# A change to a kernel

A Trainium2 kernel in raw Bass. Each change is traced through the code before it is run; then its result is given, and at the end why.

## The inputs

From the reference program:

~~~python
D_MODEL = 1024
BATCH = 1
SEQ = 256
DEPTH = 1
A_HEADS = 8
A_HEAD_DIM = 64
A_WIDTH = A_HEADS * A_HEAD_DIM
MOBA_BLOCK = 256
MOBA_TOPK = 3
MOBA_QCHUNK = 128
M_HEADS = 4
M_HEAD_DIM = 128
M_WIDTH = M_HEADS * M_HEAD_DIM
M_CONV = 4
M_CHUNK = 64
N_EXPERTS = 32
TOP_K = 4
D_FF = 1024
SWIGLU_LIMIT = 7.0
SWIGLU_ALPHA = 1.702
MOE_BLOCK = 256
ROPE_THETA = 10000.0
EPS = 1e-6
NEG = -1e30
IN_SIZES = (A_WIDTH, A_WIDTH, A_WIDTH, M_WIDTH, M_WIDTH, M_WIDTH, M_WIDTH, M_HEADS, M_HEADS, D_MODEL, D_MODEL)
IN_SPLITS = tuple(sum(IN_SIZES[:i + 1]) for i in range(len(IN_SIZES) - 1))
IN_COLS = sum(IN_SIZES)
kernel_name = 'hybrid_moba_mlstm_moe_block'
_drawn_inputs = setup_inputs
def setup_inputs(seed: int = 0) -> dict:
    key = jax.random.key(seed)
    ks = jax.random.split(key, 18)
    f32 = jnp.float32
    L = DEPTH
    def nrm(k, shape, scale):
        return jax.random.normal(k, shape, f32) * scale
    return {
        'x': nrm(ks[0], (BATCH, SEQ, D_MODEL), 1.0),
        'norm_mix_w': 1.0 + nrm(ks[1], (L, D_MODEL), 0.02),
        'w_in': nrm(ks[2], (L, D_MODEL, IN_COLS), D_MODEL ** -0.5),
        'm_conv_w': nrm(ks[3], (L, M_CONV, 2 * M_WIDTH), M_CONV ** -0.5),
        'm_conv_b': nrm(ks[4], (L, 2 * M_WIDTH), 0.01),
        'm_gate_bias': jnp.concatenate([nrm(ks[5], (L, M_HEADS), 0.1),
                                        3.0 + 3.0 * jax.random.uniform(ks[6], (L, M_HEADS), f32)], axis=-1),
        'm_head_norm_w': 1.0 + nrm(ks[7], (L, M_WIDTH), 0.02),
        'w_branch': nrm(ks[8], (L, A_WIDTH + M_WIDTH, D_MODEL), A_WIDTH ** -0.5),
        'w_out': nrm(ks[9], (L, D_MODEL, D_MODEL), D_MODEL ** -0.5),
        'norm_ffn_w': 1.0 + nrm(ks[10], (L, D_MODEL), 0.02),
        'w_router': nrm(ks[11], (L, D_MODEL, N_EXPERTS), D_MODEL ** -0.5),
        'b_router': nrm(ks[12], (L, N_EXPERTS), 0.01),
        'w_mlp1': nrm(ks[13], (L, N_EXPERTS, D_MODEL, 2 * D_FF), D_MODEL ** -0.5),
        'b_mlp1': nrm(ks[14], (L, N_EXPERTS, 2 * D_FF), 0.01),
        'w_mlp2': nrm(ks[15], (L, N_EXPERTS, D_FF, D_MODEL), D_FF ** -0.5),
        'b_mlp2': nrm(ks[16], (L, N_EXPERTS, D_MODEL), 0.01),
        'norm_final_w': 1.0 + nrm(ks[17], (D_MODEL,), 0.02),
    }
def setup_inputs(seed=0):
    import zlib
    import numpy as np
    out = dict(_drawn_inputs(seed))
    spreads = {}
    factors = {'m_conv_b': 3.531,
     'm_head_norm_w': 2.82,
     'b_mlp1': 8.0,
     'b_mlp2': 8.0,
     'norm_final_w': 2.869}
    for name, (base, spread) in spreads.items():
        noise = np.random.default_rng([zlib.crc32(name.encode()), seed]).standard_normal(out[name].shape)
        drawn = base * np.exp(spread * noise) if base else spread * noise
        out[name] = __import__('jax').numpy.asarray(drawn.astype(out[name].dtype))
    for name, factor in factors.items():
        out[name] = (out[name] * factor).astype(out[name].dtype)
    return out
~~~

## The kernel

This version passes the check below. Parts that the changes do not touch are left out, as marked.

~~~python
from contextlib import ExitStack
import numpy as np
import concourse.bass as bass
# ... lines 4 to 9 stand in the diff
AX = mybir.AxisListType.X
P = 128
S = 256
TT = S // P
D = 1024
KB = D // P
AH, ADH = 8, 64
MH, MDH = 4, 128
AW = AH * ADH
MW = MH * MDH
CONV = 4
E = 32
TOPK = 4
FF = 1024
C = 64
# ... lines 25 to 30 stand in the diff
O_MI = 3 * AW + 4 * MW
O_G = O_MI + 2 * MH
SLICES = ["mq", "mk", "mv", "aq", "ak", "av", "mo", "ga0", "ga1", "gm0", "gm1"]
# ... lines 34 to 39 left out
Q_OUT = Q_BRANCH + 4
Q_MOE = Q_OUT + 4
ITEMS = E + S * TOPK // C
PER_EXPERT = 12
# ... lines 44 to 46 left out
SLOTS = [(q + MIX_RING - 1) % MIX_RING for q in range(Q_MOE - 1)] + [MIX_RING]
SLOTS += list(range(MIX_RING + 1, RING)) + SLOTS[Q_BRANCH:Q_MOE]
assert sorted(SLOTS[Q_MOE:]) == list(range(RING))
# ... lines 50 to 58 stand in the diff
    c[:, K_ID:K_ID + P] = np.eye(P)
    inv = np.float32(10000.0) ** (-np.arange(0, ADH, 2, dtype=np.float32) / np.float32(ADH))
    for t in range(TT):
        ang = (p + P * t).astype(np.float32)[:, None] * inv[None, :].astype(np.float32)
        c[:, K_COS + ADH * t:K_COS + ADH * (t + 1)] = np.tile(np.cos(ang), 2)
        c[:, K_SIN + 32 * t:K_SIN + 32 * (t + 1)] = np.sin(ang)
    c[:, K_MASK:K_MASK + P] = np.where(p[None, :] <= p[:, None], 0.0, NEG)
    c[:, K_MASKT:K_MASKT + P] = np.where(p[:, None] <= p[None, :], 0.0, NEG)
    c[:, K_LOWER:K_LOWER + P] = p[:, None] < p[None, :]
    c[:, K_ONES:K_ONES + P] = 1.0
# ... lines 69 to 74 stand in the diff
def build(nc, x, norm_mix_w, w_in, m_conv_w, m_conv_b, m_gate_bias, m_head_norm_w, w_branch, w_out,
          norm_ffn_w, w_router, b_router, w_mlp1, b_mlp1, w_mlp2, b_mlp2, norm_final_w, table, out):
    with ExitStack() as ctx:
        def sb(name, shape, dt=F32):
            return ctx.enter_context(nc.sbuf_tensor(name, shape, dt))
        def sem(name):
            return ctx.enter_context(nc.semaphore(name))
        base = -(-nc.sbuf_base // 32) * 32
        ring = sb("ring", [P, RING, SLOT])
        cst = sb("cst", [P, K_END])
# ... lines 85 to 97 left out
        wr = sb("wr", [P, KB, E])
        brt = sb("brt", [P, E])
        st = sb("st", [P, 16])
        pre_at = -(-nc.sbuf_base // 32) * 32
        pre = sb("pre", [P, 2 * MH, S + 3])
# ... lines 103 to 115 left out
        sgm = sb("sgm", [P, TT, D])
        hm_at = -(-nc.sbuf_base // 32) * 32
# ... lines 118 to 131 left out
        wffn = smo[:, :, :].rearrange("p t n -> p (t n)")
        wfin = wm[:, :, :, :].rearrange("p h b s -> p (h b s)")[:, 0:D]
# ... lines 134 to 140 stand in the diff
        ylo = (yalo, ymlo)
        ohi = [nc.alloc_sbuf_tensor_at(f"out_hi{j}", [P, 2, D], F32R, offset=at)
               for j, at in enumerate((gr_at, qk_at, mqk_at, vaug_at))]
# ... lines 144 to 149 left out
        mx8 = sb("mx8", [P, TT, 16])
        pos = sb("pos", [P, TT, E + 1])
        gate = sb("gate", [P, TT, E + 1])
        cnt = sb("cnt", [1, 5, E])
# ... lines 154 to 169 stand in the diff
        B = [ctx.enter_context(nc.psum_tensor(f"bank{i}", [P, N], F32)) for i in range(8)]
        s_wffn = sem("norm_ffn_w_in")
        s_x, s_cst, s_rows = sem("x_in"), sem("constants_in"), sem("rows_in")
        s_small, s_small2, s_wr = sem("small_in"), sem("late_small_in"), sem("router_in")
        landed = [sem(f"slot{i}_landed") for i in range(RING)]
        slots_used = sem("slots_used")
        hi_ready, hi_used, lo_ready = sem("w_hi_ready"), sem("w_hi_used"), sem("w_lo_ready")
# ... lines 177 to 183 stand in the diff
        rows_turned, cols_ready = sem("rows_turned"), sem("cols_ready")
        xT_turned, xT_even, xT_odd = sem("xT_turned"), sem("xT_even"), sem("xT_odd")
# ... lines 186 to 199 left out
        branched, gated_br, merged = sem("branched"), sem("gated_branch"), sem("merged")
        mg_turned, mgT_ready, mixed, resid = sem("merged_turned"), sem("mergedT_ready"), sem("mixed"), sem("resid")
        logits_done, router = sem("logits_done"), sem("router")
        rexp = sem("router_exp")
        opened, gated_zero, yw_zero, b2_in, lgT_ready = (sem("opened"), sem("gated_zero"), sem("y_zero"), sem("b_mlp2_in"),
# ... lines 205 to 217 stand in the diff
        logit_sum = sem("logit_sum")
        zeros = sem("zeros")
        warmed, neg_top, chosen, gates_ready = sem("warmed"), sem("neg_top"), sem("chosen"), sem("gates_ready")
        out_sem = sem("out_stored")
        ident = cst[:, K_ID:K_ID + P]
        ones = cst[:, K_ONES:K_ONES + P]
        def wcol(i):
            return cols[:, i:i + 1]
        NORM_MIX, NORM_FFN, CONV_W, CONV_B, HEAD_W = 0, 8, 16, 48, 56
# ... lines 227 to 243 left out
        def _(sp):
            for t in range(TT):
                sp.dma_start(xs[:, t, :], x[0, t * P:(t + 1) * P, :]).then_inc(s_x, 16)
            sp.dma_start(cst[:, K_ID:K_ID + P], table[:, K_ID:K_ID + P]).then_inc(s_ident, 16)
# ... lines 248 to 253 stand in the diff
                src = w_in2[k0:k0 + HALF * P, c:c + N].rearrange("(k p) n -> p k n", p=P)
                sp.dma_start(raw(u), src).then_inc(landed[slot_of(u)], 16)
            for q0, w in ((Q_BRANCH, w_branch2), (Q_OUT, w_out2)):
                for j in range(4):
                    sp.wait_ge(slots_used, min(q0 + j - MIX_RING + 1, Q_BRANCH))
                    dst = ring[:, slot_of(q0 + j), :].rearrange("p (b n) -> p b n", b=2)
                    src = w[2 * P * j:2 * P * (j + 1), :].rearrange("(b p) n -> p b n", p=P)
                    sp.dma_start(dst, src).then_inc(landed[slot_of(q0 + j)], 16)
            def expert(e, freed):
                for i, at in enumerate(PAIRS):
                    sp.wait_ge(slots_used, freed(2 * i + 1))
# ... lines 265 to 272 left out
                    sp.dma_start(dst, src).then_inc(landed[at], 16)
            expert(0, lambda k: (Q_OUT, Q_OUT, Q_MOE)[k // 4])
            sp.wait_ge(tabled, 1)
            with sp.Fori(1, E) as e:
                before = sp.value_load(first_item[0:1, bass.ds(e, 1)], min_val=1, max_val=ITEMS - 1)
                expert(e, lambda k: before * PER_EXPERT + (Q_MOE - PER_EXPERT + k + 1))
            sp.wait_ge(out_sem, 16 * TT)
        @block.gpsimd
        def _(pool):
            pool.memset(warm[:, 1:2], 1.0).then_inc(pads, 1)
            pool.memset(pre[:, :, 0:3], 0.0).then_inc(pads, 1)
# ... lines 284 to 303 stand in the diff
            act.dma_start(rows[8:16, :], norm_ffn_w[0].rearrange("(a b) -> a b", b=P)).then_inc(s_rows, 16)
            act.dma_start(rows[16:48, :], m_conv_w[0].rearrange("j (a b) -> (j a) b", b=P)).then_inc(s_rows, 16)
# ... lines 306 to 309 left out
            for g in range(2):
                act.dma_start(gbias[:, g:g + 1], m_gate_bias[0, g * MH:(g + 1) * MH].rearrange("(h a) -> h a", a=1))\
# ... lines 312 to 319 stand in the diff
                          .then_inc(sumsq, 1)
                    act.wait_ge(meansq, TT * i + t + 1)
                    nc.scalar.activation(st[:, 4 + t:5 + t], st[:, 2 + t:3 + t], ACT.Sqrt).then_inc(root, 1)
            def take(name, outs, func=ACT.Copy):
                n = SLICES.index(name)
                act.wait_ge(slots_used, 2 * n + 2)
# ... lines 326 to 331 left out
            def split(*units):
                for u in units:
# ... lines 334 to 337 left out
                    nc.scalar.activation(hi_flat(u), ring[:, slot_of(u), :], ACT.Copy).then_inc(hi_ready, 1)
# ... lines 339 to 343 left out
            for k in (2, 3, 6, 7):
                act.wait_ge(xT_turned, k // 2 + 1)
                nc.scalar.activation(xhi[:, k, :], B[4 + k // 2][:, (k % 2) * S:(k % 2 + 1) * S], ACT.Copy,
                                     scale=wcol(NORM_MIX + k)).then_inc(xh_odd, 1)
# ... lines 348 to 350 left out
            nc.scalar.activation(wgh[:, :, 0:2 * 32].rearrange("p k (g m) -> p k g m", g=2)[:, :, :, 0:MH],
                                 wgate[:, :, :].rearrange("p k (g m) -> p k g m", g=2), ACT.Copy).then_inc(gate_hi, 1)
            split(2, 3)
            act.wait_ge(grow, 4)
            nc.scalar.activation(gr[:, 3, :], gr[:, 2, :], ACT.Exp, scale=-1.0).then_inc(gexp, 1)
# ... lines 356 to 358 left out
            def first_tap(g):
                act.wait_ge(taken["mk" if g else "mq"], 2)
                act.wait_ge(pads, 3)
                for b in range(MH * g, MH * (g + 1)):
                    nc.scalar.activation(mqk[:, b, :], pre[:, b, CONV - 1:CONV - 1 + S], ACT.Identity,
                                         scale=wcol(CONV_W + 2 * MH * (CONV - 1) + b), bias=wcol(CONV_B + b))\
# ... lines 365 to 407 left out
            def take_pT(h):
# ... lines 409 to 411 left out
                nc.scalar.activation(pt[:, h % 4, :], B[4 + h % 4][:, 0:3 * P], ACT.Copy).then_inc(pT_ready, 1)
# ... lines 413 to 436 left out
            act.dma_start(wffn, norm_ffn_w[0:1, :].broadcast_to([P, D])).then_inc(s_wffn, 16)
            act.wait_ge(apv, 4)
            act.dma_start(wfin, norm_final_w.rearrange("(a d) -> a d", a=1).broadcast_to([P, D]))\
               .then_inc(s_small2, 16)
            for t in range(TT):
                for b in range(2):
# ... lines 443 to 450 stand in the diff
                                     B[5 + 2 * t][:, :].rearrange("p (k s) -> p k s", k=4), ACT.Copy).then_inc(xT_odd, 1)
            preload(ACT.Exp)
# ... lines 453 to 455 left out
            def take_xg(ready):
                act.wait_ge(gath, ready)
                nc.scalar.activation(xg.rearrange("p (s q) -> p s q", s=ROWS),
                                     B[6][:, :].rearrange("p (q s) -> p s q", s=ROWS), ACT.Copy).then_inc(xg_out, 1)
# ... lines 460 to 473 stand in the diff
                act.wait_ge(normed, t + 1)
                act.dma_start(out[0, t * P:(t + 1) * P, :], xn[:, t, :]).then_inc(out_sem, 16)
        @block.tensor
        def _(pe):
            mm = nc.tensor.matmul
            def keep_warm(n, table):
                for _ in range(n):
                    mm(B[7][:, 0:S], table[:, 0:P], table[:, 0:S], start=True, stop=True)
            def turn():
                pe.wait_ge(xn_ready, TT)
                for k in range(KB):
# ... lines 485 to 496 left out
            def project(n, between=None):
                if n >= 2:
                    pe.wait_ge(taken[SLICES[n - 2]], 2)
                for u in (2 * n, 2 * n + 1):
# ... lines 501 to 529 left out
                    last.then_inc(slots_used, 1)
# ... lines 531 to 536 left out
            nc.tensor.transpose(B[0][:, 0:60], rows[:, :], ident[0:60, 0:60]).then_inc(rows_turned, 1)
# ... lines 538 to 646 left out
            def turn_merged(t):
                for k in range(KB):
                    if k % 4 == 0:
                        pe.wait_ge(merged, 2 * t + k // 4 + 1)
# ... lines 651 to 654 left out
            for c in range(2 * TT):
# ... lines 656 to 680 left out
                else:
                    last.then_inc(slots_used, 4)
            for c in range(2 * TT):
# ... lines 684 to 688 left out
                for part in range(3):
# ... lines 690 to 693 left out
                    for k in range(KB):
# ... lines 695 to 702 left out
                        last = mm(B[(c + 2) % 4][:, :], y[:, k, :], w[:, k % 2, n * N:(n + 1) * N],
                                  start=(part == 0 and k == 0), stop=(part == 2 and k == KB - 1))
                if c < 2 * TT - 1:
                    last.then_inc(mixed, 1)
                else:
                    last.then_inc(slots_used, 4)
                if c == 0:
                    turn_merged(1)
            keep_warm(8, cst)
            turn_tile(1)
            pe.wait_ge(s_wr, 16 * 2)
            pe.wait_ge(xT_even, 2)
            pe.wait_ge(xT_odd, 2)
            for a in range(2):
                for j in range(4):
                    last = mm(B[4][j * E:(j + 1) * E, 0:S], wr[:, 2 * j + a, :], xnT[:, 2 * j + a, :],
                              start=(a == 0), stop=(a == 1), skip_group_check=True)
            last.then_inc(logits_done, 1)
            pe.wait_ge(lgT_ready, 1)
            for t in range(TT):
                last = nc.tensor.transpose(B[5][:, t * P:(t + 1) * P], lgT[:, t * P:(t + 1) * P], ident)
            last.then_inc(logits_done, 1)
            keep_warm(3, cst)
            pe.wait_ge(chosen, 1)
            sel = [lg[:, t, 1, :] for t in range(TT)]
            lower = cst[:, K_LOWER:K_LOWER + P]
            mm(B[4][0:1, 0:E], ones[:, 0:1], sel[0], start=True, stop=False)
            mm(B[4][0:1, 0:E], ones[:, 0:1], sel[1], start=False, stop=True).then_inc(counted, 1)
            mm(B[6][:, 0:E], lower, sel[0], start=True, stop=True)
            mm(B[6][:, E:2 * E], lower, sel[1], start=True, stop=False)
            mm(B[6][:, E:2 * E], ones, sel[0], start=False, stop=True).then_inc(ranked, 1)
            def gather(ready):
                pe.wait_ge(onehot, ready)
                for t in range(TT):
                    for g in range(2):
# ... lines 738 to 787 stand in the diff
                        for g in range(2):
                            last = mm(B[4 + u][g * C:(g + 1) * C, :], xgT[:, k % 4, k // 4, :],
                                      ring[:, q, u * FF + g * N:u * FF + (g + 1) * N],
                                      start=False, stop=(k == KB - 1), skip_group_check=True)
                    if k % 2:
                        last.then_inc(slots_used, 2)
                scatter(scat)
                gather(2 * i + 4)
                pe.wait_ge(act_ready, i + 1)
                for j in range(4):
                    last = nc.tensor.transpose(B[7 if j < 2 else 4][:, (j % 2) * P:(j % 2 + 1) * P],
                                               actv[:, j * P:(j + 1) * P], ident)
                    if j == 1:
# ... lines 801 to 807 stand in the diff
                    q = PAIRS[4 + h]
                    pe.wait_ge(landed[q], e * 16 + 16 * (loads_before(Q_MOE + KB + 2 * h) + 1))
                    for j in range(4):
                        for g in range(2):
                            last = mm(B[7][g * C:(g + 1) * C, :], actT[:, j, h * C:(h + 1) * C],
                                      ring[:, q + j // 2, (j % 2) * D + g * N:(j % 2) * D + (g + 1) * N],
# ... lines 814 to 820 stand in the diff
        @block.vector
        def _(dve):
            v = nc.vector
            def norm(i, t):
                n = TT * i + t + 1
                dve.wait_ge(sumsq, n)
                v.tensor_scalar(st[:, 2 + t:3 + t], st[:, t:t + 1], 1.0 / D, EPS, ALU.mult, ALU.add).then_inc(meansq, 1)
# ... lines 828 to 835 left out
            for t in range(TT):
                norm(0, t)
                v.tensor_scalar(xn[:, t, :], xs[:, t, :], st[:, 6 + t:7 + t], None, ALU.mult).then_inc(xn_ready, 1)
# ... lines 839 to 846 left out
            for half in range(2):
                for k in (4 * half, 4 * half + 1):
                    dve.wait_ge(xT_turned, k // 2 + 1)
                    src = B[4 + k // 2][:, (k % 2) * S:(k % 2 + 1) * S]
                    v.tensor_scalar(xhi[:, k, :], src, wcol(NORM_MIX + k), None, ALU.mult).then_inc(xh_even, 1)
                for k in range(4 * half, 4 * half + 4):
# ... lines 853 to 858 left out
                    v.scalar_tensor_tensor(out=xlo[:, k, :], in0=src, scalar=wcol(NORM_MIX + k),
                                           in1=xhi[:, k, :].bitcast(F32), op0=ALU.mult, op1=ALU.subtract).then_inc(xlow, 1)
# ... lines 861 to 863 left out
            v.tensor_tensor(wgl[:, :, 0:2 * 32].rearrange("p k (g m) -> p k g m", g=2)[:, :, :, 0:MH],
                            wgate[:, :, :].rearrange("p k (g m) -> p k g m", g=2),
                            wgh[:, :, 0:2 * 32].bitcast(F32).rearrange("p k (g m) -> p k g m", g=2)[:, :, :, 0:MH],
                            ALU.subtract).then_inc(gate_lo, 1)
# ... lines 868 to 871 left out
            v.tensor_scalar(gr[:, 0, :], B[4][0:MH, 0:S], gbias[:, 0:1], None, ALU.add).then_inc(grow, 1)
            dve.wait_ge(f_moved, 1)
            v.tensor_scalar(gr[:, 1, :], gr[:, 1, :], gbias[:, 1:2], None, ALU.add).then_inc(grow, 1)
            dve.wait_ge(grow, 2)
            v.tensor_scalar(gr[:, 2, :], gr[:, 1, :], -1.0, None, ALU.mult).then_inc(grow, 1)
# ... lines 877 to 880 left out
            v.tensor_scalar(gr[:, 3, :], gr[:, 3, :], 1.0, None, ALU.add).then_inc(grow, 1)
            dve.wait_ge(gexp, 2)
            v.scalar_tensor_tensor(out=gr[:, 4, :], in0=gr[:, 1, :], scalar=0.0, in1=gr[:, 3, :],
                                   op0=ALU.min, op1=ALU.subtract).then_inc(grow, 1)
            dve.wait_ge(grow, 6)
            v.tensor_tensor_scan(gr[:, 2, :], gr[:, 4, :], gr[:, 4, :], 0.0, ALU.add, ALU.bypass).then_inc(grow, 1)
            dve.wait_ge(grow, 7)
            v.tensor_tensor(gr[:, 5, :], gr[:, 0, :], gr[:, 2, :], ALU.subtract).then_inc(grow, 1)
# ... lines 889 to 891 left out
            v.tensor_scalar(gr[:, 6, :], gr[:, 4, :], -1.0, None, ALU.mult).then_inc(grow, 1)
            v.scalar_tensor_tensor(out=gr[:, 7, :], in0=gr[:, 2, :], scalar=-1.0, in1=gr[:, 4, :],
                                   op0=ALU.mult, op1=ALU.subtract).then_inc(grow, 1)
# ... lines 895 to 991 left out
            v.tensor_tensor(hall, hall, smo[:, :, :].rearrange("p t n -> p (t n)"), ALU.mult).then_inc(ym, 1)
            lows(15)
            mask = cst[:, K_MASK:K_MASK + P]
            def head_max(h):
                dve.wait_ge(scored, h + 1)
                o = B[4 + h % 4]
                for t in range(TT):
                    d = o[:, 2 * P * t:2 * P * t + P]
                    v.tensor_tensor(d, d, mask, ALU.add).then_inc(masked, 1)
                dve.wait_ge(masked, 2 * h + 2)
                for t in range(TT):
                    lo, hi = (0, P) if t == 0 else (P, 3 * P)
                    v.tensor_reduce(am[:, h, 0, t:t + 1], o[:, lo:hi], AX, ALU.max).then_inc(smax, 1)
                dve.wait_ge(smax, 2 * h + 2)
                v.tensor_scalar(am[:, h, 1, :], am[:, h, 0, :], -ADH ** -0.5, None, ALU.mult).then_inc(nsmax, 1)
# ... lines 1007 to 1014 left out
            def take_yaT(j):
                dve.wait_ge(apv, j + 1)
                src = B[4 + 2 * (j % 2)][:, 0:S]
                v.tensor_copy(yhi[:, j, :], src).then_inc(yhi_ready, 1)
                dve.wait_ge(yhi_ready, (0, 0, MH, MH)[j] + j + 1)
                v.tensor_tensor(yalo[:, j, :], src, yhi[:, j, :].bitcast(F32), ALU.subtract).then_inc(yaT_ready, 1)
# ... lines 1021 to 1028 left out
            for b in range(MH):
                dve.wait_ge(ym_turned, MH // 2)
                src = B[4 + b // 2 * 2 + 1][:, (b % 2) * S:(b % 2 + 1) * S]
                v.tensor_scalar(yhi[:, MH + b, :], src, wcol(HEAD_W + b), None, ALU.mult).then_inc(yhi_ready, 1)
                dve.wait_ge(yhi_ready, 2 + b + 1)
# ... lines 1034 to 1046 left out
            def take_merged_lo(t):
                for b in range(2):
                    dve.wait_ge(mgT_ready, 2 * t + b + 1)
                    v.tensor_tensor(mlo[t][:, 4 * b:4 * b + 4, :], B[4 + 2 * t + b][:, :].rearrange("p (k s) -> p k s", k=4),
                                    mhi[t][:, 4 * b:4 * b + 4, :].bitcast(F32), ALU.subtract).then_inc(mlo_ready, 1)
            dve.wait_ge(taken["gm1"], 2)
            for c in range(2 * TT):
# ... lines 1054 to 1056 left out
                else:
                    dve.wait_ge(slots_used, Q_OUT)
                cut = slice(n * N, (n + 1) * N)
                v.tensor_tensor(sga[:, t, cut], B[2 - 2 * (c % 2)][:, :], sga[:, t, cut], ALU.mult).then_inc(gated_br, 1)
                v.tensor_tensor(sgm[:, t, cut], B[2 - 2 * (c % 2) + 1][:, :], sgm[:, t, cut], ALU.mult).then_inc(gated_br, 1)
                dve.wait_ge(gated_br, 2 * c + 2)
                v.tensor_tensor(mg[:, t, cut], sga[:, t, cut], sgm[:, t, cut], ALU.add).then_inc(merged, 1)
                if c < 2:
                    lows(26 + 2 * c, 27 + 2 * c)
# ... lines 1066 to 1080 stand in the diff
                                       op0=ALU.mult, op1=ALU.mult).then_inc(xn_ready, 1)
                dve.wait_ge(xT_turned, 4 + 2 * t + 1)
                v.tensor_copy(xnT[:, 0:4, t * P:(t + 1) * P], B[4 + 2 * t][:, :].rearrange("p (k s) -> p k s", k=4))\
                 .then_inc(xT_even, 1)
            for c in range(2 * TT):
# ... lines 1086 to 1091 stand in the diff
            dve.wait_ge(logits_done, 2)
            v.tensor_reduce(lg[:, :, 5, :], B[5][:, 0:TT * P].rearrange("p (t j e) -> p t e j", t=TT, j=4), AX, ALU.add)\
# ... lines 1094 to 1102 left out
            v.tensor_scalar(mx8[:, :, 8:9], mx8[:, :, 0:1], -1.0, None, ALU.mult).then_inc(neg_top, 1)
# ... lines 1104 to 1110 left out
            v.tensor_scalar(cnt[:, 0, :], B[4][0:1, 0:E], C + 0.5, 1.0, ALU.is_gt, ALU.add).then_inc(count_step, 1)
            v.tensor_scalar(cnt[:, 1, :], B[4][0:1, 0:E], 2 * C + 0.5, None, ALU.is_gt).then_inc(count_step, 1)
            v.tensor_scalar(cnt[:, 2, :], B[4][0:1, 0:E], 3 * C + 0.5, None, ALU.is_gt).then_inc(count_step, 1)
            dve.wait_ge(count_step, 3)
            v.tensor_tensor(cnt[:, 0, :], cnt[:, 0, :], cnt[:, 1, :], ALU.add).then_inc(count_step, 1)
            dve.wait_ge(count_step, 4)
            v.tensor_tensor(cnt[:, 0, :], cnt[:, 0, :], cnt[:, 2, :], ALU.add).then_inc(count_step, 1)
            dve.wait_ge(count_step, 5)
            v.tensor_tensor_scan(cnt[:, 3, :], cnt[:, 0, :], cnt[:, 0, :], 0.0, ALU.add, ALU.bypass).then_inc(count_step, 1)
            v.memset(first_item[:, 0:1], 0).then_inc(count_step, 1)
            dve.wait_ge(count_step, 7)
            v.tensor_copy(first_item[:, 1:E + 1], cnt[:, 3, :]).then_inc(firsts, 1)
            v.tensor_scalar(first_item[:, E + 1:E + 2], cnt[:, 3, E - 1:E], 1.0, None, ALU.add).then_inc(firsts, 1)
            dve.wait_ge(ranked, 1)
            for t in range(TT):
                v.scalar_tensor_tensor(out=pos[:, t, 0:E], in0=B[6][:, t * E:(t + 1) * E], scalar=1.0,
                                       in1=lg[:, t, 1, :], op0=ALU.add, op1=ALU.mult).then_inc(pos_step, 1)
            dve.wait_ge(pos_step, 2)
            v.tensor_scalar(pos[:, :, 0:E], pos[:, :, 0:E], -1.0, None, ALU.add).then_inc(pos_ready, 1)
            v.memset(pos[:, :, E:E + 1], -1.0).then_inc(pos_ready, 1)
            v.memset(gate[:, :, E:E + 1], 0.0).then_inc(pos_ready, 1)
# ... lines 1132 to 1136 left out
            def one_hots(e, i):
                places, at = place(e, i)
                for t in range(TT):
                    v.tensor_scalar(oneh[:, t, :], places, at[t], None, ALU.is_equal).then_inc(onehot, 1)
            def take_xgT(ready):
                dve.wait_ge(xg_turned, ready)
# ... lines 1143 to 1148 left out
            v.tensor_tensor(lg[:, :, 4, :], lg[:, :, 2, :], lg[:, :, 1, :], ALU.mult).then_inc(router, 1)
            dve.wait_ge(router, 1)
            v.tensor_reduce(mx8[:, :, 9:10].rearrange("p t a -> p (t a)"), lg[:, :, 4, :], AX, ALU.add).then_inc(router, 1)
            dve.wait_ge(router, 2)
            v.reciprocal(mx8[:, :, 10:11], mx8[:, :, 9:10]).then_inc(router, 1)
            dve.wait_ge(router, 3)
# ... lines 1155 to 1163 stand in the diff
                            cst[0:1, K_IOTA:K_IOTA + ITEMS].unsqueeze(2).broadcast_to([1, ITEMS, E]), ALU.is_le)\
             .then_inc(count_step, 1)
            dve.wait_ge(count_step, 8)
            v.tensor_reduce(item_sum[:, 0:ITEMS], spread, AX, ALU.add).then_inc(count_step, 1)
            dve.wait_ge(count_step, 9)
            v.tensor_copy(item_expert[:, 0:ITEMS], item_sum[:, 0:ITEMS]).then_inc(tabled, 1)
            dve.wait_ge(gt_turned, 1)
            v.tensor_copy(gatedT, B[5][:, 0:S]).then_inc(gT_ready, 1)
            take_xgT(1)
            dve.wait_ge(tabled, 1)
            items = dve.value_load(first_item[0:1, E:E + 1], min_val=1, max_val=ITEMS - 1)
            with dve.Fori(0, items) as i:
                e = dve.value_load(item_expert[0:1, bass.ds(i, 1)], min_val=0, max_val=E)
                places, at = place(e, i)
# ... lines 1178 to 1203 stand in the diff
                    cut = slice(n * N, (n + 1) * N)
                    v.tensor_tensor(xs[:, t, cut], B[2 * t + n][:, :], xs[:, t, cut], ALU.add).then_inc(resid, 1)
            dve.wait_ge(s_small2, 16)
            for t in range(TT):
                norm(2, t)
                v.scalar_tensor_tensor(out=xn[:, t, :], in0=xs[:, t, :], scalar=st[:, 6 + t:7 + t], in1=wfin,
                                       op0=ALU.mult, op1=ALU.mult).then_inc(normed, 1)
_INS = ["x", "norm_mix_w", "w_in", "m_conv_w", "m_conv_b", "m_gate_bias", "m_head_norm_w", "w_branch", "w_out",
        "norm_ffn_w", "w_router", "b_router", "w_mlp1", "b_mlp1", "w_mlp2", "b_mlp2", "norm_final_w"]
# ... lines 1213 to 1219 stand in the diff
        arrays[f"in_{name}_dram"] = a
        args.append(nc.dram_tensor(f"in_{name}_dram", a.shape, mybir.dt.from_np(a.dtype), kind="ExternalInput").ap())
# ... lines 1222 to 1228 left out
~~~

## The check

Each version is built for the chip and then run in the instruction-level simulator with its race detector on. The run must end, and the outputs must be finite and agree with the reference within bounds. A version can fail by a data race, a semaphore race, a deadlock, NaN or inf, wrong values, a read of memory that it has not written, or a refusal by the build. The simulator fills memory that was never written with NaN and refuses most reads of bytes that still belong to an earlier tile.

## Change 1, to the kernel above

~~~diff
--- before.py
+++ after.py
@@ -4,6 +4,7 @@
 from concourse import mybir
 F32 = mybir.dt.float32
 F32R = mybir.dt.float32r
+BF16 = mybir.dt.bfloat16
 I32 = mybir.dt.int32
 ALU = mybir.AluOpType
 ACT = mybir.ActivationFunctionType
@@ -25,6 +26,8 @@
 NR = S // C
 LIMIT = 7.0
 ALPHA = 1.702
+SIG_TOP = float(np.float32(1.0) / (np.float32(1.0) + np.exp(-np.float32(ALPHA) * np.float32(LIMIT))))
+PIECES = 3
 EPS = 1e-6
 NEG = -1e30
 N = 512
@@ -50,9 +53,9 @@
 PAIRS = [SLOTS[Q_MOE + k] for k in range(0, PER_EXPERT, 2)]
 assert all(SLOTS[Q_MOE + 2 * i + 1] == at + 1 for i, at in enumerate(PAIRS))
 ROWS = 4
-K_ID, K_COS, K_SIN = 0, 128, 256
-K_MASK, K_MASKT, K_LOWER, K_ONES = 320, 448, 576, 704
-K_IOTA, K_SEL, K_END = 832, 1088, 1600
+K_ID, K_GATE, K_COS, K_SIN = 0, 128, 130, 258
+K_MASK, K_MASKT, K_LOWER, K_ONES = 322, 450, 578, 706
+K_IOTA, K_SEL, K_ROW, K_END = 834, 1090, 1602, 1636
 def constants():
     c = np.zeros((P, K_END), np.float32)
     p = np.arange(P)
@@ -69,6 +72,8 @@
     c[:, K_IOTA:K_IOTA + S] = np.arange(S)
     for h in range(MH):
         c[h, K_SEL + P * h:K_SEL + P * (h + 1)] = 1.0
+    for e in range(E):
+        c[[e, E + e, 2 * E + e], K_ROW + e] = 1.0
     return c
 def slot_of(q):
     return SLOTS[q]
@@ -134,7 +139,6 @@
         wgh = nc.alloc_sbuf_tensor_at("w_gate_hi", [P, KB, P], F32R, offset=sgm_at)
         wgl = nc.alloc_sbuf_tensor_at("w_gate_lo", [P, KB, P], F32R, offset=sgm_at + 4 * KB * P)
         lgT = rt[:, 0, 0:S]
-        b1row = pre[0:1, :, :].rearrange("p a s -> p (a s)")[:, 0:2 * FF]
         yhi = nc.alloc_sbuf_tensor_at("yhi", [P, 2 * MH, S], F32R, offset=pre_at)
         yalo = nc.alloc_sbuf_tensor_at("yalo", [P, 4, S], F32R, offset=rt_at)
         ymlo = nc.alloc_sbuf_tensor_at("ymlo", [P, MH, S], F32R, offset=hm_at)
@@ -154,16 +158,24 @@
         first_item = sb("first_item", [1, E + 2], I32)
         item_expert = sb("item_expert", [1, ITEMS + 1], I32)
         item_sum = sb("item_sum", [1, ITEMS + 1])
+        b1p = sb("b1p", [PIECES * E, 2 * FF], BF16)
+        row_of = sb("row_of", [PIECES * E, C], BF16)
+        y_at = -(-nc.sbuf_base // 32) * 32
+        y_room = sb("y_room", [P, 2, N])
+        y_hi = nc.alloc_sbuf_tensor_at("moe_y_hi", [P, N], F32R, offset=y_at)
+        y_lo = nc.alloc_sbuf_tensor_at("moe_y_lo", [P, N], F32R, offset=y_at + 4 * N)
+        ohT = nc.alloc_sbuf_tensor_at("one_hot_T", [P, TT, P], F32R, offset=hm_at + 4 * S)
+        b2t = sb("b2t", [P, N])
+        slot_gate = sb("slot_gate", [P, 1])
+        b1raw = sgm[0:PIECES * E, :, :].rearrange("p t n -> p (t n)")
         moe = sga[:, :, :].rearrange("p t n -> p (t n)")
         moe2 = sgm[:, :, :].rearrange("p t n -> p (t n)")
         xgT = moe[:, 0:N].rearrange("p (j g s) -> p j g s", j=4, g=2)
         xg = moe2[:, 3 * N:4 * N]
-        glu = moe[:, N:2 * N]
         lin = moe[:, 2 * N:3 * N]
         actv = moe[:, 3 * N:4 * N]
         sig = moe2[:, 0:N]
         actT = moe2[:, N:2 * N].rearrange("p (j c) -> p j c", j=4)
-        yw = moe2[:, 2 * N:3 * N]
         oneh = hm[:, :, 0, 0:C]
         gated = hm[:, :, 1, :]
         gatedT = smo[:, 0, 0:S]
@@ -177,7 +189,7 @@
         s_ident, gate_pad, gate_hi, gate_lo = sem("ident_in"), sem("w_gate_padded"), sem("w_gate_hi"), sem("w_gate_lo")
         s_gate = sem("w_gate_in")
         mlo_ready = sem("merged_lo")
-        yhi_ready = sem("y_hi_ready")
+        yhi_ready = sem("mixer_y_hi_ready")
         xh_even, xh_odd, xlow = sem("x_hi_even"), sem("x_hi_odd"), sem("x_lo")
         sumsq, meansq, root, rstd = sem("sumsq"), sem("meansq"), sem("root"), sem("rstd")
         xn_ready = sem("xn_ready")
@@ -205,13 +217,15 @@
                                                         sem("logitsT_ready"))
         firsts = sem("first_items")
         ranked, pos_ready, counted, tabled = sem("ranked"), sem("pos_ready"), sem("counted"), sem("tabled")
-        b1_in, b1_free = sem("b1_in"), sem("b1_free")
+        b1_in, b1_step, b1_ready = sem("b1_in"), sem("b1_step"), sem("b1_pieces")
+        row_ready, biased = sem("bias_row_ready"), sem("biased")
         onehot, gath, xg_out, xg_turned, xg_ready = (sem("onehot"), sem("gathered"), sem("xg_out"), sem("xg_turned"),
                                                       sem("xg_ready"))
         gated_ready, gt_turned, gT_ready = sem("gated_ready"), sem("gates_turned"), sem("gatedT_ready")
-        glu_ready, lin_ready, sig_ready, act_ready = sem("glu_ready"), sem("lin_ready"), sem("sigmoid_ready"), sem("act_ready")
+        lin_ready, sig_ready, act_ready = sem("lin_ready"), sem("sigmoid_ready"), sem("act_ready")
+        gate_summed = sem("slot_gate_ready")
         turned_a, turned_b, actT_a, actT_b = sem("act_turned_a"), sem("act_turned_b"), sem("actT_a_ready"), sem("actT_b_ready")
-        yw_ready, scat, normed = sem("y_ready"), sem("scattered"), sem("normed")
+        yh_ready, yl_ready, scat, normed = sem("y_hi_ready"), sem("y_lo_ready"), sem("scattered"), sem("normed")
         rope_step, diag_half, router_step = sem("rope_step"), sem("diag_half"), sem("router_step")
         count_step, pos_step, glin = sem("count_step"), sem("pos_step"), sem("glu_times_lin")
         last_rows, last_scat = sem("last_rows"), sem("last_scattered")
@@ -248,6 +262,9 @@
             for u in range(Q_BRANCH):
                 if u == 3:
                     sp.dma_start(cst[:, K_ID + P:K_END], table[:, K_ID + P:K_END]).then_inc(s_cst, 16)
+                if u == 5:
+                    sp.dma_start(wr[:, :, :], w_router[0].rearrange("(k p) n -> p k n", p=P)).then_inc(s_wr, 16)
+                    sp.dma_start(brt[:, :], b_router[0:1, :].broadcast_to([P, E])).then_inc(s_wr, 16)
                 if u >= MIX_RING:
                     sp.wait_ge(slots_used, u - MIX_RING + 1)
                 c, k0 = COL[SLICES[u // 2]], (u % 2) * HALF * P
@@ -284,20 +301,9 @@
             pool.memset(vaug[:, :, :, MDH:MDH + 1], 1.0).then_inc(pads, 1)
             pool.memset(wgh[:, :, :].bitcast(F32), 0.0).then_inc(gate_pad, 1)
             pool.memset(wgl[:, :, :].bitcast(F32), 0.0).then_inc(gate_pad, 1)
-            pool.dma_start(wr[:, :, :], w_router[0].rearrange("(k p) n -> p k n", p=P)).then_inc(s_wr, 16)
-            pool.dma_start(brt[:, :], b_router[0:1, :].broadcast_to([P, E])).then_inc(s_wr, 16)
-            pool.wait_ge(merged, 2 * TT)
-            pool.memset(yw, 0.0).then_inc(yw_zero, 1)
-            pool.wait_ge(yw_zero, 1)
-            for g in range(2):
-                pool.dma_start(yw[g * C:g * C + E, :], b_mlp2[0, :, g * N:(g + 1) * N]).then_inc(b2_in, 16)
-            pool.wait_ge(slots_used, Q_MOE)
-            pool.dma_start(b1row, b_mlp1[0, 0:1, :]).then_inc(b1_in, 16)
-            pool.wait_ge(tabled, 1)
-            with pool.Fori(1, E) as e:
-                before = pool.value_load(first_item[0:1, bass.ds(e, 1)], min_val=1, max_val=ITEMS - 1)
-                pool.wait_ge(b1_free, before)
-                pool.dma_start(b1row, b_mlp1[0, bass.ds(e, 1), :]).then_inc(b1_in, 16)
+            pool.memset(y_hi[:, :].bitcast(F32), 0.0).then_inc(yw_zero, 1)
+            pool.memset(y_lo[:, :].bitcast(F32), 0.0).then_inc(yw_zero, 1)
+            pool.memset(b2t[:, :], 0.0).then_inc(yw_zero, 1)
         @block.scalar
         def _(act):
             act.dma_start(rows[0:8, :], norm_mix_w[0].rearrange("(a b) -> a b", b=P)).then_inc(s_rows, 16)
@@ -312,8 +318,11 @@
                    .then_inc(s_small, 16)
             def preload(func):
                 nc.scalar.activation(warm[:, 0:1], warm[:, 1:2], func).then_inc(warmed, 1)
-            def norm_root(i):
-                for t in range(TT):
+            def norm_root(i, between=(None, None)):
+                for t in range(TT):
+                    if t and between[0]:
+                        between[0]()
+                        between[1]()
                     if i:
                         act.wait_ge(resid, 2 * TT * (i - 1) + 2 * (t + 1))
                         nc.scalar.activation(xn[:, t, :], xs[:, t, :], ACT.Square, accum_out=st[:, t:t + 1])\
@@ -443,8 +452,19 @@
                     act.wait_ge(mg_turned, 2 * t + b + 1)
                     src = B[4 + 2 * t + b][:, :].rearrange("p (k s) -> p k s", k=4)
                     nc.scalar.activation(mhi[t][:, 4 * b:4 * b + 4, :], src, ACT.Copy).then_inc(mgT_ready, 1)
+            act.wait_ge(merged, 2 * TT)
+            for part in range(PIECES):
+                act.dma_start(b1raw[part * E:(part + 1) * E, :], b_mlp1[0]).then_inc(b1_in, 16)
+            act.wait_ge(yw_zero, 3)
+            for g in range(2):
+                act.dma_start(b2t[g * C:g * C + E, :], b_mlp2[0, :, g * N:(g + 1) * N]).then_inc(b2_in, 16)
+            def b1_piece(part, ready):
+                act.wait_ge(b1_step, ready)
+                rows_of = slice(0, (PIECES, 2, 1)[part] * E)
+                nc.scalar.activation(b1p[rows_of, :], b1raw[rows_of, :], ACT.Copy).then_inc(b1_ready, 1)
             preload(ACT.Sqrt)
-            norm_root(1)
+            b1_piece(0, 1)
+            norm_root(1, (lambda: b1_piece(1, 2), lambda: b1_piece(2, 3)))
             for t in range(TT):
                 act.wait_ge(xT_turned, 4 + 2 * t + 2)
                 nc.scalar.activation(xnT[:, 4:8, t * P:(t + 1) * P],
@@ -460,14 +480,15 @@
             take_xg(1)
             items = act.value_load(first_item[0:1, E:E + 1], min_val=1, max_val=ITEMS - 1)
             with act.Fori(0, items) as i:
-                act.wait_ge(glu_ready, i + 1)
-                nc.scalar.activation(sig, glu, ACT.Sigmoid, scale=ALPHA).then_inc(sig_ready, 1)
+                act.wait_ge(slots_used, i * PER_EXPERT + (Q_MOE + KB))
+                nc.scalar.activation(sig, B[4][:, :], ACT.Sigmoid, scale=ALPHA).then_inc(sig_ready, 1)
                 take_xg(i + 2)
                 act.wait_ge(turned_b, i + 1)
                 nc.scalar.activation(actT[:, 2:4, :], B[4][:, 0:2 * P].rearrange("p (j c) -> p j c", j=2), ACT.Copy)\
                   .then_inc(actT_b, 1)
+                act.wait_ge(gate_summed, i + 1)
                 act.wait_ge(slots_used, i * PER_EXPERT + (Q_MOE + PER_EXPERT))
-                nc.scalar.activation(yw, B[7][:, :], ACT.Copy).then_inc(yw_ready, 1)
+                nc.scalar.activation(y_hi[:, :], B[7][:, :], ACT.Copy, scale=slot_gate[:, 0:1]).then_inc(yh_ready, 1)
             preload(ACT.Sqrt)
             norm_root(2)
             for t in range(TT):
@@ -738,50 +759,68 @@
                         last = mm(B[6][g * C:(g + 1) * C, :], oneh[:, t, :], xn[:, t, g * N:(g + 1) * N],
                                   start=(t == 0), stop=(t == TT - 1), skip_group_check=True)
                 last.then_inc(gath, 1)
+            def turn_router_gates(ready):
+                pe.wait_ge(gated_ready, ready)
+                for t in range(TT):
+                    last = nc.tensor.transpose(B[5][:, t * P:(t + 1) * P], gated[:, t, :], ident)
+                last.then_inc(gt_turned, 1)
             def turn_gates(ready):
                 pe.wait_ge(gated_ready, ready)
                 for t in range(TT):
-                    last = nc.tensor.transpose(B[5][:, t * P:(t + 1) * P], gated[:, t, :], ident)
+                    last = mm(B[5][:, t * (P + TT):(t + 1) * (P + TT)], gated[:, t, :], cst[:, K_ID:K_ID + P + TT],
+                              start=True, stop=True)
                 last.then_inc(gt_turned, 1)
             def turn_rows(ready):
                 pe.wait_ge(xg_out, ready)
                 for j in range(4):
                     last = nc.tensor.transpose(B[6][:, j * P:(j + 1) * P], xg[:, j * P:(j + 1) * P], ident)
                 last.then_inc(xg_turned, 1)
-            def scatter(done):
+            def scatter_b2():
                 for t in range(TT):
                     for g in range(2):
                         for c in range(2):
                             o = c * C
-                            last = mm(B[2 * t + g][o:o + C, :], gatedT[g * C:(g + 1) * C, t * P + o:t * P + o + C],
-                                      yw[g * C:(g + 1) * C, :], start=False, stop=False, skip_group_check=True)
+                            mm(B[2 * t + g][o:o + C, :], gatedT[g * C:(g + 1) * C, t * P + o:t * P + o + C],
+                               b2t[g * C:(g + 1) * C, :], start=False, stop=False, skip_group_check=True)
+            def scatter(done):
+                for t in range(TT):
+                    for y in (y_hi, y_lo):
+                        for g in range(2):
+                            last = mm(B[2 * t + g][:, :], ohT[g * C:(g + 1) * C, t, :], y[g * C:(g + 1) * C, :],
+                                      start=False, stop=False, skip_group_check=True)
                     last.then_inc(done, 1)
             keep_warm(3, cst)
             pe.wait_ge(pos_ready, 1)
             gather(2)
-            turn_gates(2)
+            turn_router_gates(2)
             turn_rows(1)
             keep_warm(3, cst)
             pe.wait_ge(b2_in, 32)
-            pe.sem_inc(yw_ready, 1)
+            pe.wait_ge(yw_zero, 3)
+            pe.sem_inc(yh_ready, 1)
+            pe.sem_inc(yl_ready, 1)
             pe.wait_ge(opened, 2 * TT)
+            pe.wait_ge(gT_ready, 1)
+            scatter_b2()
+            pe.wait_ge(b1_ready, PIECES)
             pe.wait_ge(tabled, 1)
             items = pe.value_load(first_item[0:1, E:E + 1], min_val=1, max_val=ITEMS - 1)
             with pe.Fori(0, items) as i:
                 e = pe.value_load(item_expert[0:1, bass.ds(i, 1)], min_val=0, max_val=E - 1)
                 pe.wait_ge(gT_ready, i + 1)
-                pe.wait_ge(b1_in, 16 * e + 16)
+                pe.wait_ge(row_ready, i + 1)
                 for u in range(2):
                     for g in range(2):
-                        last = mm(B[4 + u][g * C:(g + 1) * C, :], ones[0:1, 0:C],
-                                  b1row[0:1, u * FF + g * N:u * FF + (g + 1) * N], start=True, stop=False,
+                        last = mm(B[4 + u][g * C:(g + 1) * C, :], row_of[:, :],
+                                  b1p[:, u * FF + g * N:u * FF + (g + 1) * N], start=True, stop=False,
                                   skip_group_check=True)
-                last.then_inc(b1_free, 1)
+                last.then_inc(biased, 1)
                 pe.wait_ge(xg_ready, i + 1)
                 for k in range(KB):
                     q = slot_of(Q_MOE + k)
                     if k == 1:
-                        pe.wait_ge(yw_ready, i + 1)
+                        pe.wait_ge(yh_ready, i + 1)
+                        pe.wait_ge(yl_ready, i + 1)
                     if k % 2 == 0:
                         pe.wait_ge(landed[q], e * 16 + 16 * (loads_before(Q_MOE + k) + 1))
                     for u in range(2):
@@ -801,7 +840,7 @@
                         last.then_inc(turned_a, 1)
                 last.then_inc(turned_b, 1)
                 turn_rows(i + 2)
-                turn_gates(2 * i + 4)
+                turn_gates(3 * i + 5)
                 pe.wait_ge(actT_a, i + 1)
                 pe.wait_ge(actT_b, i + 1)
                 for h in range(2):
@@ -814,7 +853,8 @@
                                       start=(j == 0 and h == 0), stop=(j == 3 and h == 1), skip_group_check=True)
                     last.then_inc(slots_used, 2)
             pe.wait_ge(gT_ready, items + 1)
-            pe.wait_ge(yw_ready, items + 1)
+            pe.wait_ge(yh_ready, items + 1)
+            pe.wait_ge(yl_ready, items + 1)
             pe.sem_inc(last_rows, 1)
             pe.wait_ge(last_rows, 1)
             scatter(last_scat)
@@ -1066,15 +1106,26 @@
                 if c == 2:
                     take_merged_lo(0)
             take_merged_lo(1)
+            def b1_rest(part):
+                dve.wait_ge(b1_ready, part + 1)
+                rows_of = slice(part * E, 2 * E)
+                v.tensor_tensor(b1raw[rows_of, :], b1raw[rows_of, :], b1p[rows_of, :], ALU.subtract).then_inc(b1_step, 1)
             for t in range(TT):
                 for n in range(2):
                     c = 2 * t + n
                     cut = slice(n * N, (n + 1) * N)
+                    if c == 2:
+                        b1_rest(0)
                     if c < 2 * TT - 1:
                         dve.wait_ge(mixed, c + 1)
                     else:
                         dve.wait_ge(slots_used, Q_MOE)
                     v.tensor_tensor(xs[:, t, cut], B[(c + 2) % 4][:, :], xs[:, t, cut], ALU.add).then_inc(resid, 1)
+                    if c == 0:
+                        dve.wait_ge(b1_in, 16 * PIECES)
+                        v.tensor_scalar(b1raw[:, FF:2 * FF], b1raw[:, FF:2 * FF], 1.0, None, ALU.add).then_inc(b1_step, 1)
+                    if c == 2:
+                        b1_rest(1)
                 norm(1, t)
                 dve.wait_ge(s_wffn, 16)
                 v.scalar_tensor_tensor(out=xn[:, t, :], in0=xs[:, t, :], scalar=st[:, 6 + t:7 + t], in1=wffn,
@@ -1086,6 +1137,7 @@
                 v.memset(B[c][:, :], 0.0).then_inc(opened, 1)
             dve.wait_ge(ymT_ready, MH)
             v.memset(gated, 0.0).then_inc(gated_zero, 1)
+            v.memset(ohT[:, :, :].bitcast(F32), 0.0).then_inc(gated_zero, 1)
             dve.wait_ge(s_wr, 16 * 2)
             dve.wait_ge(logits_done, 1)
             v.tensor_copy(lgT, B[4][:, 0:S]).then_inc(lgT_ready, 1)
@@ -1155,9 +1207,13 @@
             v.tensor_tensor(gate[:, :, 0:E], lg[:, :, 4, :], mx8[:, :, 10:11].broadcast_to([P, TT, E]), ALU.mult)\
              .then_inc(gates_ready, 1)
             dve.wait_ge(gates_ready, 1)
-            dve.wait_ge(gated_zero, 1)
+            dve.wait_ge(gated_zero, 2)
             for g in range(2):
                 v.tensor_copy(gated[:, :, g * C:g * C + E], gate[:, :, 0:E]).then_inc(gated_ready, 1)
+            def bias_row(e):
+                v.tensor_copy(row_of[:, :], cst[0:PIECES * E, bass.ds(e + K_ROW, 1)].broadcast_to([PIECES * E, C]))\
+                 .then_inc(row_ready, 1)
+            v.tensor_copy(row_of[:, :], cst[0:PIECES * E, K_ROW:K_ROW + 1].broadcast_to([PIECES * E, C])).then_inc(row_ready, 1)
             spread = qk[0:1, :, :, :].rearrange("p a t n -> p (a t n)")[:, 0:ITEMS * E].rearrange("p (i e) -> p i e", e=E)
             dve.wait_ge(mg_turned, 2 * TT)
             v.tensor_tensor(spread, cnt[:, 3, :].unsqueeze(1).broadcast_to([1, ITEMS, E]),
@@ -1178,26 +1234,38 @@
                 dve.wait_ge(gt_turned, i + 1)
                 for t in range(TT):
                     v.tensor_scalar(gated[:, t, :].rearrange("p (g s) -> p g s", g=2),
-                                    places.unsqueeze(1).broadcast_to([P, 2, C]), at[t],
-                                    gate[:, t, bass.ds(e, 1)], ALU.is_equal, ALU.mult).then_inc(gated_ready, 1)
+                                    places.unsqueeze(1).broadcast_to([P, 2, C]), at[t], None, ALU.is_equal)\
+                     .then_inc(gated_ready, 1)
+                v.tensor_copy(cst[:, K_GATE:K_GATE + TT], gate[:, :, bass.ds(e, 1)].rearrange("p t a -> p (t a)"))\
+                 .then_inc(gated_ready, 1)
                 dve.wait_ge(gath, i + 1)
-                one_hots(dve.value_load(item_expert[0:1, bass.ds(i + 1, 1)], min_val=0, max_val=E), i + 1)
+                after_this = dve.value_load(item_expert[0:1, bass.ds(i + 1, 1)], min_val=0, max_val=E)
+                one_hots(after_this, i + 1)
+                dve.wait_ge(biased, i + 1)
+                bias_row(after_this)
                 dve.wait_ge(slots_used, i * PER_EXPERT + (Q_MOE + KB))
-                v.tensor_scalar(glu, B[4][:, :], LIMIT, None, ALU.min).then_inc(glu_ready, 1)
-                v.tensor_scalar(lin, B[5][:, :], LIMIT, -LIMIT, ALU.min, ALU.max).then_inc(lin_ready, 1)
-                dve.wait_ge(glu_ready, i + 1)
+                v.tensor_scalar(lin, B[5][:, :], LIMIT + 1.0, 1.0 - LIMIT, ALU.min, ALU.max).then_inc(lin_ready, 1)
                 dve.wait_ge(lin_ready, i + 1)
-                v.scalar_tensor_tensor(out=lin, in0=lin, scalar=1.0, in1=glu, op0=ALU.add, op1=ALU.mult)\
+                dve.wait_ge(sig_ready, i + 1)
+                v.scalar_tensor_tensor(out=lin, in0=sig, scalar=SIG_TOP, in1=lin, op0=ALU.min, op1=ALU.mult)\
                  .then_inc(glin, 1)
                 dve.wait_ge(glin, i + 1)
-                dve.wait_ge(sig_ready, i + 1)
-                v.tensor_tensor(actv.rearrange("p (s q) -> p q s", s=ROWS), lin.rearrange("p (q s) -> p q s", s=ROWS),
-                                sig.rearrange("p (q s) -> p q s", s=ROWS), ALU.mult).then_inc(act_ready, 1)
+                v.scalar_tensor_tensor(out=actv.rearrange("p (s q) -> p q s", s=ROWS),
+                                       in0=B[4][:, :].rearrange("p (q s) -> p q s", s=ROWS), scalar=LIMIT,
+                                       in1=lin.rearrange("p (q s) -> p q s", s=ROWS), op0=ALU.min, op1=ALU.mult)\
+                 .then_inc(act_ready, 1)
                 dve.wait_ge(turned_a, i + 1)
                 v.tensor_copy(actT[:, 0:2, :], B[7][:, 0:2 * P].rearrange("p (j c) -> p j c", j=2)).then_inc(actT_a, 1)
                 take_xgT(i + 2)
                 dve.wait_ge(gt_turned, i + 2)
-                v.tensor_copy(gatedT, B[5][:, 0:S]).then_inc(gT_ready, 1)
+                v.tensor_copy(ohT[:, :, :], B[5][:, 0:TT * (P + TT)].rearrange("p (t s) -> p t s", t=TT)[:, :, 0:P])\
+                 .then_inc(gT_ready, 1)
+                v.tensor_reduce(slot_gate[:, :], B[5][:, P:P + TT * (P + TT + 1)].rearrange("p (t s) -> p t s", t=TT)[:, :, 0],
+                                AX, ALU.add).then_inc(gate_summed, 1)
+                dve.wait_ge(gate_summed, i + 1)
+                dve.wait_ge(yh_ready, i + 2)
+                v.scalar_tensor_tensor(out=y_lo[:, :], in0=B[7][:, :], scalar=slot_gate[:, 0:1],
+                                       in1=y_hi[:, :].bitcast(F32), op0=ALU.mult, op1=ALU.subtract).then_inc(yl_ready, 1)
             for t in range(TT):
                 dve.wait_ge(last_scat, t + 1)
                 for n in range(2):
@@ -1213,7 +1281,7 @@
 def kernel(**inputs):
     import concourse.bacc as _bacc
     from concourse.bass_utils import run_bass_kernel_spmd as _run
-    nc = _bacc.Bacc("TRN2", target_bir_lowering=False, num_devices=1)
+    nc = _bacc.Bacc("TRN2", target_bir_lowering=False, num_devices=1, dynamic_dma_scratch_size=1024)
     arrays, args = {}, []
     for name in _INS:
         a = np.ascontiguousarray(inputs[name])
~~~

### Trace

1. The hunks, in order.
- Constants: BF16, SIG_TOP and PIECES=3 are added. `cst` gains K_GATE (columns 128:130) and K_ROW (1602:1636), and all other columns shift.
- Buffers: `b1row`, `glu` and `yw` go. `b1p` and `row_of` (bf16, 96 partitions), `y_hi`, `y_lo`, `ohT`, `b2t`, `slot_gate` and `b1raw` (over `sgm`) come.
- Semaphores: b1_step, b1_ready, row_ready, biased, gate_summed, yh_ready and yl_ready come.
- SP takes over the router loads. Pool keeps memsets only.
- ACT loads b1 three times, loads b2, rounds the pieces, takes the sigmoid from B[4], and writes `y_hi` scaled by `slot_gate`.
- PE: one-hot turn with two gate columns into B[5], scatter_b2, scatter in hi and lo, bf16 bias matmuls.
- DVE: b1_rest, bias_row, one-hot `gated`, a write of `cst` K_GATE, new SwiGLU order, `ohT`, `slot_gate` and `y_lo`.
- Build: the DMA scratch becomes 1024.

2. Space. The new tensors take 4096 + 128 + 4096 + 2048 + 4 bytes per partition, about 10.4 KB, and `cst` grows by 36·4 = 144 bytes. The argument `dynamic_dma_scratch_size=1024` appears meant to cut the scratch reserve. The total cannot be formed from the printed lines, so nothing is claimed.

3. Does `ohT` overlap `gated` or `oneh`? It starts at float 256 of `hm` and spans 256 floats. `oneh` is `hm[:, :, 0, 0:C]` and `gated` is `hm[:, :, 1, :]`. If rows are 128 wide and four per t, these use 0:64, 128:256, 512:576 and 640:768, and `ohT` uses 256:512. They are disjoint; the shape of `hm` itself is in a line left out.

4. Gate columns. Each `mm` writes 130 columns, 0:130 and 130:260 of B[5], inside one bank. The wanted sums sit at 128 (t=0, first gate column) and 130+129 = 259 (t=1, second). The view starts at 128 with pitch 131, giving 128 and 259. The indices are right. gated_ready is 2 before the loop and rises by 3 per trip: 5 at i=0, 8 at i=1, and `turn_gates(3*i+5)` matches.

5. Deadlock in the b1 chain? ACT runs `b1_piece(0, 1)`, then norm t=0, then pieces 1 and 2. DVE adds 1.0 after c=0 (b1_step=1), runs norm(1,0) on ACT's t=0 square, at c=2 runs `b1_rest(0)` (step 2) once b1_ready is 1, then `b1_rest(1)` (step 3) once it is 2. Every wait has an earlier producer.

6. Values of the pieces. Piece 0 rounds rows 0:96. `b1_rest(0)` subtracts on `slice(0, 64)`, and piece 1 rounds rows 0:64 into mid. `b1_rest(1)` uses `rows_of = slice(part * E, 2 * E)`, rows 32:64. Piece 2 then rounds rows 0:32 of `b1raw`, which that subtraction never touched. Rows 0:32 of `b1p` therefore hold mid again, and the low piece is lost. The K_ROW column sums e, 32+e and 64+e, giving hi + mid + mid. In the linear half, about 1.0 after the added one, mid can reach roughly 0.004. This is a real numerical error whose weight against the bound is not known.

7. SwiGLU. `lin` becomes clamp(lin+1, -6, 8), which fits the added 1.0. `sig` is capped at SIG_TOP, which agrees with a sigmoid of a clamped argument. `B[4]` is read by ACT and then by DVE after `sig_ready`, while DVE's earlier read is of B[5], another bank. PE overwrites B[4] only after `act_ready`. Clean.

8. Who reads the new K_GATE columns? `keep_warm` executes `mm(B[7][:, 0:S], table[:, 0:P], table[:, 0:S], ...)` with S=256, so `keep_warm(3, cst)` reads `cst[:, 0:256]`, columns 128:130 included. These were constant cosine data before. Now DVE writes them each trip with `v.tensor_copy(cst[:, K_GATE:K_GATE + TT], ...)`.

9. Is the last `keep_warm(3, cst)` ordered before the first such write? PE order is `turn_router_gates(2)` (gt_turned=1), `turn_rows(1)` (xg_turned=1), `keep_warm(3, cst)`, then `pe.wait_ge(b2_in, 32)`. At i=0 DVE has passed `take_xgT(1)`, which waits for xg_turned 1, `tabled`, and `dve.wait_ge(gt_turned, i + 1)`, which is 1. Both PE increments precede the warm-up matmuls. The wait on `gath` stands after the write and also names an earlier PE instruction. The inner lines of `take_xgT` are partly left out, but `keep_warm` has no `then_inc`, and PE's next increments (`yh_ready`, `yl_ready`) are awaited by DVE only at the end of trip 0. No printed edge orders the read of `cst[:, 128:130]` against the write. The Trainium skill's architecture overview says engines are independent and that unsynchronised access to the same memory is a hazard.

10. Readers of B[5] at the end of a trip. DVE runs `v.tensor_copy(ohT...).then_inc(gT_ready, 1)` and afterwards `v.tensor_reduce(slot_gate[:, :], B[5]...)` with `gate_summed`. PE at trip 1 waits for `gT_ready` 2, reached by the copy, and `row_ready` 2, reached by `bias_row` earlier in trip 0. It then writes `B[4 + u]` with u=1, `start=True`, into B[5]. PE's waits on `yh_ready` and `yl_ready`, which do follow the reduction, come only at k == 1, after the bias matmuls and the first k=0 matmuls. ACT's `gate_summed` wait does not bind PE before that point, since `xg_ready` comes from the earlier `take_xgT(i + 2)`.

11. Could the second-layer matmuls between hide step 10? They need only actT_a and actT_b, neither of which follows the reduction. They give time but no edge. So DVE's read of B[5] in trip 0 and PE's write in trip 1 are unordered, and the PSUM page of the Trainium skill warns that a TensorE write beside a VectorE read of one bank and quadrant is a collision. With at least E items, trip 1 always occurs, and every trip up to the last repeats it.

12. Remaining places. `slot_gate` is rewritten in trip i+1 only after DVE waited `yh_ready` i+2 in trip i, so ACT has read it. `y_hi` is rewritten after `slots_used` 12 of the trip, later than the k=1 scatter. `row_of` is rewritten after `biased` i+1. K_ROW + 32 = 1634 lies inside 1636. These hold.

13. Weighing. Two accesses lack an edge on every schedule: the warm-up read of `cst[:, 128:130]` against DVE's gate write, met first, and the B[5] reduction against the next item's bias matmul. The doubled mid piece would only matter at the final comparison. The forecast is a data race reported around the first trip of the expert loop; the main doubt is whether the detector reports pairs that are separated in time, in which case wrong values would follow.

Verdict before the run: it fails with a data race (chance of passing: 7 in 100).

### Result

The version failed with a data race.

~~~text
RaceCondition: Single-core race (core 0)
WRITE(cst) without proper synchronization with prior op READ(cst) which is PE instruction #1061, but this WRITE is only synchronized with PE instructions through #1058.
Prior Instruction I-1809 :  PE Matmult out=[dt.float32@bank7_set:[[512, 128], [1, 256]]] in=[dt.float32@cst_set:[[1636, 128], [1, 256]], dt.float32@cst_set:[[1636, 128], [1, 128]]] start_tensor_calc=True stop_tensor_calc=True tile_size=(128, 128) tile_position=(0, 0) 
Current Instruction I-2636 : DVE TensorCopy out=[dt.float32@cst_set+128:[[1636, 128], [1, 2]]] in=[dt.float32@gate_set:R[DVE_tmp_2637][[66, 128], [33, 2]]]  update:S[gated_ready]++1
~~~

## Trying a fix

Steps 8 and 9 found it: PE #1061 is the last matmul of `keep_warm(3, cst)`, reading columns 0:256, while the DVE TensorCopy at `cst_set+128` is ordered only through #1058, `turn_rows(1)`. Steps 10 and 6 name the open B[5] read and wrong b1 rows; both are mended.

~~~diff
--- before.py
+++ after.py
@@ -794,6 +794,6 @@
             gather(2)
             turn_router_gates(2)
+            keep_warm(3, cst)
             turn_rows(1)
-            keep_warm(3, cst)
             pe.wait_ge(b2_in, 32)
             pe.wait_ge(yw_zero, 3)
@@ -1109,5 +1109,5 @@
             def b1_rest(part):
                 dve.wait_ge(b1_ready, part + 1)
-                rows_of = slice(part * E, 2 * E)
+                rows_of = slice(0, (2 - part) * E)
                 v.tensor_tensor(b1raw[rows_of, :], b1raw[rows_of, :], b1p[rows_of, :], ALU.subtract).then_inc(b1_step, 1)
             for t in range(TT):
@@ -1259,9 +1259,9 @@
                 take_xgT(i + 2)
                 dve.wait_ge(gt_turned, i + 2)
-                v.tensor_copy(ohT[:, :, :], B[5][:, 0:TT * (P + TT)].rearrange("p (t s) -> p t s", t=TT)[:, :, 0:P])\
-                 .then_inc(gT_ready, 1)
                 v.tensor_reduce(slot_gate[:, :], B[5][:, P:P + TT * (P + TT + 1)].rearrange("p (t s) -> p t s", t=TT)[:, :, 0],
                                 AX, ALU.add).then_inc(gate_summed, 1)
                 dve.wait_ge(gate_summed, i + 1)
+                v.tensor_copy(ohT[:, :, :], B[5][:, 0:TT * (P + TT)].rearrange("p (t s) -> p t s", t=TT)[:, :, 0:P])\
+                 .then_inc(gT_ready, 1)
                 dve.wait_ge(yh_ready, i + 2)
                 v.scalar_tensor_tensor(out=y_lo[:, :], in0=B[7][:, :], scalar=slot_gate[:, 0:1],
~~~

The increment of `xg_turned` now follows the warm-up reads in PE order, and `gT_ready` follows the finished B[5] reduction. No semaphore count changes, and no wait gains a circular producer. The pieces become high, middle and low in rows 64:96, 32:64 and 0:32. The remaining risk is a further fault later in the loop, hidden by the early stop, or one in lines left out. A pass is more likely than not. Chance of passing: 80 in 100.

The patched version passed the check.

The run confirms that moving the warm-ups ahead of `turn_rows(1)` removes the reported race; the patched version was not run on a chip. The patch cures the fault in order, not in the message alone. It gives up warming between `turn_rows(1)` and the wait on `b2_in`, and puts the `ohT` copy behind the finished reduction. The B[5] and b1 hunks follow from the code.

## Why change 1 failed

The rule is the checker's, backed by the Trainium skill's overview of independent engines: an unordered read and write of the same SBUF bytes is a hazard. A discarded product does not exempt the read, and an increment covers only what precedes it in PE order. In the passing kernel these columns were constants that nothing rewrote.

A chip would take no harm from this pair, by the code (not run): the warm-up products in B[7] are discarded, and the second layer opens B[7] anew with `start`.

The trace in hindsight. Steps 8 and 9 decided it, with the right cause.

Step 1, "all other columns shift": K_ID stays at 0; only the tables after it move.

Step 9, "(`yh_ready`, `yl_ready`) are awaited by DVE only at the end of trip 0": DVE awaits only `yh_ready`; it never awaits `yl_ready`.

Step 11, "They need only actT_a and actT_b": the second-layer matmuls also wait on `landed[q]`, which gives no edge from the reduction either, so the conclusion stands.

Step 12, "the k=1 scatter": only the waits stand at k == 1; `scatter(scat)` follows the whole k loop, still before `slots_used` reaches its end value.

Step 13, "wrong values would follow": no run shown tests this, since the patched version mends the doubled middle piece of step 6 together with the race.

Steps 10 and 11 name a second fault, real by the code but not in the message. The patched version lacks it, since the reduction now precedes the copy that raises `gT_ready`.

Step 3 guessed the shape of `hm`; step 9 leaned on partly omitted `take_xgT` lines; step 2 left space open, now settled as fitting.

To carry over. When a change starts writing columns inside a table that was constant, list every reader whose range takes in those columns, including warm-up matmuls whose results are discarded and which increment no semaphore. For each engine, find the edge that orders its last such read before the write, and the edge that orders any later read after it.
